# Slot schedule for the last retention head, and for loading the first output-projection operands (M1 and M4), during the final gate GEMM

A Trainium2 kernel in Tile, reviewed for correctness before it was run.

## The reference

~~~python
import math
import jax, jax.numpy as jnp
from jax import lax
import numpy as np
D_MODEL = 2048
BATCH = 1
SEQ = 256
DEPTH = 2
GRID_W = 64
CTX_LEN = 256
N_MIXERS = 2
N_RET_LAYERS = (DEPTH + 1) // 2
N_ATTN_LAYERS = DEPTH // 2
RET_HEADS = 8
RET_DK = D_MODEL // RET_HEADS
RET_DV = 2 * RET_DK
RET_CHUNK = 128
RET_QK_W = RET_HEADS * RET_DK
RET_V_W = RET_HEADS * RET_DV
RET_IN = 2 * RET_QK_W + 2 * RET_V_W
ATTN_HEADS = 16
ATTN_KV_HEADS = 4
ATTN_HEAD_DIM = D_MODEL // ATTN_HEADS
ATTN_GROUP = ATTN_HEADS // ATTN_KV_HEADS
WINDOW = 128
ATTN_BLOCK = 128
ATTN_Q_W = ATTN_HEADS * ATTN_HEAD_DIM
ATTN_KV_W = ATTN_KV_HEADS * ATTN_HEAD_DIM
ATTN_IN = 2 * ATTN_Q_W + 2 * ATTN_KV_W
ROPE_BASE = 10000.0
EPS = 1e-6
NEG_INF = -1e30
kernel_name = 'hybrid_retention_swa_prefix_dit'
def _rms_norm(x, gain):
    xf = x.astype(jnp.float32)
    y = xf * lax.rsqrt(jnp.mean(xf * xf, axis=-1, keepdims=True) + EPS)
    return (y * gain.astype(jnp.float32)).astype(x.dtype)
def _rope_axis(x, pos):
    n2 = x.shape[-1] // 2
    inv = ROPE_BASE ** (-jnp.arange(n2, dtype=jnp.float32) / n2)
    ang = pos.astype(jnp.float32)[:, None] * inv[None, :]
    cos, sin = jnp.cos(ang), jnp.sin(ang)
    xf = x.astype(jnp.float32)
    x1, x2 = xf[..., :n2], xf[..., n2:]
    return jnp.concatenate([x1 * cos - x2 * sin, x1 * sin + x2 * cos], axis=-1).astype(x.dtype)
def _rope_2d(x, row, col):
    half = x.shape[-1] // 2
    return jnp.concatenate([_rope_axis(x[..., :half], row), _rope_axis(x[..., half:], col)], axis=-1)
def _heads(t, n, d):
    b, l, _ = t.shape
    return t.reshape(b, l, n, d).transpose(0, 2, 1, 3)
def _retention_chunked(q, k, v, log_gamma, s0, inclusive):
    b, h, l, dk = q.shape
    dv = v.shape[-1]
    n = l // RET_CHUNK
    qc = q.reshape(b, h, n, RET_CHUNK, dk)
    kc = k.reshape(b, h, n, RET_CHUNK, dk)
    vc = v.reshape(b, h, n, RET_CHUNK, dv)
    idx = jnp.arange(RET_CHUNK, dtype=jnp.float32)
    diff = idx[:, None] - idx[None, :]
    allowed = (diff >= 0) if inclusive else (diff > 0)
    lg = log_gamma[:, None, None]
    decay = jnp.where(allowed[None], jnp.exp(lg * jnp.maximum(diff, 0.0)[None]), 0.0)
    scores = jnp.einsum('bhnid,bhnjd->bhnij', qc, kc) * decay[None, :, None]
    inner = jnp.einsum('bhnij,bhnjv->bhniv', scores, vc)
    q_w = jnp.exp(log_gamma[:, None] * (idx + 1.0)[None])[None, :, None, :, None]
    k_w = jnp.exp(log_gamma[:, None] * (RET_CHUNK - 1.0 - idx)[None])[None, :, None, :, None]
    chunk_decay = jnp.exp(log_gamma * RET_CHUNK)[None, :, None, None]
    xs = (jnp.moveaxis(qc * q_w, 2, 0), jnp.moveaxis(kc * k_w, 2, 0), jnp.moveaxis(vc, 2, 0))
    def step(state, blk):
        qb, kb, vb = blk
        out = jnp.einsum('bhid,bhdv->bhiv', qb, state)
        state = chunk_decay * state + jnp.einsum('bhjd,bhjv->bhdv', kb, vb)
        return state, out
    s_fin, cross = lax.scan(step, s0, xs)
    out = inner + jnp.moveaxis(cross, 0, 2)
    return out.reshape(b, h, l, dv), s_fin
def _retention_bidir(q, k, v, lg_f, lg_b, s0_f, s0_b):
    o_f, s_f = _retention_chunked(q, k, v, lg_f, s0_f, True)
    flip = lambda t: jnp.flip(t, axis=2)
    o_b, s_b = _retention_chunked(flip(q), flip(k), flip(v), lg_b, s0_b, False)
    return o_f + flip(o_b), s_f, s_b
def _retention_mixer(h_lat, h_ctx, w_in, logit_f, logit_b, norm_gain, w_out, row, col, with_ctx_out):
    lg_f = jax.nn.log_sigmoid(logit_f.astype(jnp.float32))
    lg_b = jax.nn.log_sigmoid(logit_b.astype(jnp.float32))
    def project(h):
        p = h @ w_in
        q = _heads(p[..., :RET_QK_W], RET_HEADS, RET_DK).astype(jnp.float32) * (RET_DK ** -0.5)
        k = _heads(p[..., RET_QK_W:2 * RET_QK_W], RET_HEADS, RET_DK).astype(jnp.float32)
        v = _heads(p[..., 2 * RET_QK_W:2 * RET_QK_W + RET_V_W], RET_HEADS, RET_DV).astype(jnp.float32)
        g = p[..., 2 * RET_QK_W + RET_V_W:]
        return q, k, v, g
    def finish(o, g):
        b, h, l, dv = o.shape
        on = o * lax.rsqrt(jnp.mean(o * o, axis=-1, keepdims=True) + EPS)
        on = on.transpose(0, 2, 1, 3).reshape(b, l, h * dv) * norm_gain.astype(jnp.float32)
        return (on.astype(g.dtype) * jax.nn.silu(g)) @ w_out
    q_c, k_c, v_c, g_c = project(h_ctx)
    q_l, k_l, v_l, g_l = project(h_lat)
    q_l = _rope_2d(q_l, row, col)
    k_l = _rope_2d(k_l, row, col)
    b = h_lat.shape[0]
    zeros = jnp.zeros((b, RET_HEADS, RET_DK, RET_DV), jnp.float32)
    o_c, s_f, s_b = _retention_bidir(q_c, k_c, v_c, lg_f, lg_b, zeros, zeros)
    o_l, _, _ = _retention_bidir(q_l, k_l, v_l, lg_f, lg_b, s_f, s_b)
    y_l = finish(o_l.astype(jnp.float32), g_l).astype(h_lat.dtype)
    y_c = finish(o_c, g_c).astype(h_ctx.dtype) if with_ctx_out else None
    return y_l, y_c
def _attn_out(o, g, w_out):
    b, _, _, l, _ = o.shape
    o = o.transpose(0, 3, 1, 2, 4).reshape(b, l, ATTN_Q_W)
    return (o * jax.nn.silu(g)) @ w_out
def _attention_mixer(h_lat, h_ctx, w_in, q_gain, k_gain, sink, w_out, row, col, with_ctx_out):
    qd, kvd = ATTN_Q_W, ATTN_KV_W
    scale = ATTN_HEAD_DIM ** -0.5
    sink_g = sink.astype(jnp.float32).reshape(ATTN_KV_HEADS, ATTN_GROUP)
    p_l = h_lat @ w_in
    q_l = _rms_norm(_heads(p_l[..., :qd], ATTN_HEADS, ATTN_HEAD_DIM), q_gain)
    k_l = _rms_norm(_heads(p_l[..., qd:qd + kvd], ATTN_KV_HEADS, ATTN_HEAD_DIM), k_gain)
    v_l = _heads(p_l[..., qd + kvd:qd + 2 * kvd], ATTN_KV_HEADS, ATTN_HEAD_DIM)
    g_l = p_l[..., qd + 2 * kvd:]
    q_l = _rope_2d(q_l, row, col)
    k_l = _rope_2d(k_l, row, col)
    b, _, l, _ = q_l.shape
    q_l = q_l.reshape(b, ATTN_KV_HEADS, ATTN_GROUP, l, ATTN_HEAD_DIM)
    p_c = h_ctx @ (w_in if with_ctx_out else w_in[:, qd:qd + 2 * kvd])
    off = qd if with_ctx_out else 0
    k_c = _rms_norm(_heads(p_c[..., off:off + kvd], ATTN_KV_HEADS, ATTN_HEAD_DIM), k_gain)
    v_c = _heads(p_c[..., off + kvd:off + 2 * kvd], ATTN_KV_HEADS, ATTN_HEAD_DIM)
    n_ctx = k_c.shape[2]
    nb = l // ATTN_BLOCK
    qb = q_l.reshape(b, ATTN_KV_HEADS, ATTN_GROUP, nb, ATTN_BLOCK, ATTN_HEAD_DIM)
    def band(t):
        tp = jnp.pad(t, ((0, 0), (0, 0), (ATTN_BLOCK, ATTN_BLOCK), (0, 0)))
        tp = tp.reshape(b, ATTN_KV_HEADS, nb + 2, ATTN_BLOCK, ATTN_HEAD_DIM)
        return jnp.concatenate([tp[:, :, :-2], tp[:, :, 1:-1], tp[:, :, 2:]], axis=3)
    kb, vb = band(k_l), band(v_l)
    s_win = jnp.einsum('bkgnid,bknjd->bkgnij', qb, kb).astype(jnp.float32) * scale
    s_ctx = jnp.einsum('bkgnid,bkcd->bkgnic', qb, k_c).astype(jnp.float32) * scale
    i_idx = jnp.arange(ATTN_BLOCK)[None, :, None]
    j_idx = jnp.arange(3 * ATTN_BLOCK)[None, None, :]
    n_idx = jnp.arange(nb)[:, None, None]
    q_pos = n_idx * ATTN_BLOCK + i_idx
    k_pos = n_idx * ATTN_BLOCK - ATTN_BLOCK + j_idx
    valid = (jnp.abs(q_pos - k_pos) <= WINDOW) & (k_pos >= 0) & (k_pos < l)
    s_win = jnp.where(valid, s_win, NEG_INF)
    sink_col = jnp.broadcast_to(sink_g[None, :, :, None, None, None], s_win.shape[:-1] + (1,))
    probs = jax.nn.softmax(jnp.concatenate([s_win, s_ctx, sink_col], axis=-1), axis=-1)
    p_win = probs[..., :3 * ATTN_BLOCK].astype(vb.dtype)
    p_ctx = probs[..., 3 * ATTN_BLOCK:3 * ATTN_BLOCK + n_ctx].astype(v_c.dtype)
    o_l = (jnp.einsum('bkgnij,bknjd->bkgnid', p_win, vb)
           + jnp.einsum('bkgnic,bkcd->bkgnid', p_ctx, v_c))
    o_l = o_l.reshape(b, ATTN_KV_HEADS, ATTN_GROUP, l, ATTN_HEAD_DIM)
    y_l = _attn_out(o_l, g_l, w_out)
    y_c = None
    if with_ctx_out:
        q_c = _rms_norm(_heads(p_c[..., :qd], ATTN_HEADS, ATTN_HEAD_DIM), q_gain)
        q_c = q_c.reshape(b, ATTN_KV_HEADS, ATTN_GROUP, n_ctx, ATTN_HEAD_DIM)
        s_c = jnp.einsum('bkgid,bkcd->bkgic', q_c, k_c).astype(jnp.float32) * scale
        sink_c = jnp.broadcast_to(sink_g[None, :, :, None, None], s_c.shape[:-1] + (1,))
        p_c_attn = jax.nn.softmax(jnp.concatenate([s_c, sink_c], axis=-1), axis=-1)[..., :n_ctx]
        o_c = jnp.einsum('bkgic,bkcd->bkgid', p_c_attn.astype(v_c.dtype), v_c)
        y_c = _attn_out(o_c, p_c[..., qd + 2 * kvd:], w_out)
    return y_l, y_c
def setup_inputs(seed: int = 0) -> dict:
    key = jax.random.key(seed)
    ks = jax.random.split(key, 20)
    f32 = jnp.float32
    def nrm(k, shape, s):
        return jax.random.normal(k, shape, f32) * s
    e = 5.0 + jnp.arange(RET_HEADS, dtype=f32)
    gamma_logit = jnp.log1p(-jnp.exp2(-e)) + e * math.log(2.0)
    return {
        'x': nrm(ks[0], (BATCH, SEQ, D_MODEL), 1.0),
        'c': nrm(ks[1], (BATCH, D_MODEL), 1.0),
        'ctx': nrm(ks[2], (BATCH, CTX_LEN, D_MODEL), 1.0),
        'c_ctx': nrm(ks[3], (D_MODEL,), 1.0),
        'norm_gain': 1.0 + nrm(ks[4], (DEPTH, D_MODEL), 0.1),
        'ada_w': nrm(ks[5], (DEPTH, D_MODEL, 3 * D_MODEL), 0.5 * D_MODEL ** -0.5),
        'ada_b': nrm(ks[6], (DEPTH, 3 * D_MODEL), 0.01),
        'ret_w_in': nrm(ks[7], (N_RET_LAYERS, D_MODEL, RET_IN), D_MODEL ** -0.5),
        'ret_decay_logit_fwd': gamma_logit[None] + nrm(ks[8], (N_RET_LAYERS, RET_HEADS), 0.1),
        'ret_decay_logit_bwd': gamma_logit[None] + nrm(ks[9], (N_RET_LAYERS, RET_HEADS), 0.1),
        'ret_norm_gain': 1.0 + nrm(ks[10], (N_RET_LAYERS, RET_V_W), 0.1),
        'ret_w_out': nrm(ks[11], (N_RET_LAYERS, RET_V_W, D_MODEL), RET_V_W ** -0.5),
        'attn_w_in': nrm(ks[12], (N_ATTN_LAYERS, D_MODEL, ATTN_IN), D_MODEL ** -0.5),
        'attn_q_gain': 1.0 + nrm(ks[13], (N_ATTN_LAYERS, ATTN_HEAD_DIM), 0.1),
        'attn_k_gain': 1.0 + nrm(ks[14], (N_ATTN_LAYERS, ATTN_HEAD_DIM), 0.1),
        'attn_sink': nrm(ks[15], (N_ATTN_LAYERS, ATTN_HEADS), 0.5),
        'attn_w_out': nrm(ks[16], (N_ATTN_LAYERS, ATTN_Q_W, D_MODEL), ATTN_Q_W ** -0.5),
    }
def reference(x, c, ctx, c_ctx, norm_gain, ada_w, ada_b, ret_w_in, ret_decay_logit_fwd,
              ret_decay_logit_bwd, ret_norm_gain, ret_w_out, attn_w_in, attn_q_gain,
              attn_k_gain, attn_sink, attn_w_out):
    l = x.shape[1]
    rows = l // GRID_W
    row = jnp.repeat(jnp.arange(rows, dtype=jnp.int32), GRID_W)
    col = jnp.tile(jnp.arange(GRID_W, dtype=jnp.int32), rows)
    c_act = jax.nn.silu(c)
    cc_act = jax.nn.silu(c_ctx)
    for i in range(DEPTH):
        j = i // N_MIXERS
        with_ctx_out = i < DEPTH - 1
        mod_l = c_act @ ada_w[i] + ada_b[i]
        mod_c = cc_act @ ada_w[i] + ada_b[i]
        sh_l, sc_l, gt_l = jnp.split(mod_l, 3, axis=-1)
        sh_c, sc_c, gt_c = jnp.split(mod_c, 3, axis=-1)
        h_l = _rms_norm(x, norm_gain[i]) * (1 + sc_l[:, None]) + sh_l[:, None]
        h_c = _rms_norm(ctx, norm_gain[i]) * (1 + sc_c) + sh_c
        if i % N_MIXERS == 0:
            y_l, y_c = _retention_mixer(h_l, h_c, ret_w_in[j], ret_decay_logit_fwd[j],
                                        ret_decay_logit_bwd[j], ret_norm_gain[j], ret_w_out[j],
                                        row, col, with_ctx_out)
        else:
            y_l, y_c = _attention_mixer(h_l, h_c, attn_w_in[j], attn_q_gain[j], attn_k_gain[j],
                                        attn_sink[j], attn_w_out[j], row, col, with_ctx_out)
        x = x + gt_l[:, None] * y_l
        if with_ctx_out:
            ctx = ctx + gt_c * y_c
    return x
_drawn_inputs = setup_inputs
def setup_inputs(seed=0):
    import zlib
    import numpy as np
    out = dict(_drawn_inputs(seed))
    spreads = {}
    factors = {'ada_b': 5.403,
     'ret_norm_gain': 2.837,
     'attn_q_gain': 8.0,
     'attn_k_gain': 8.0,
     'attn_sink': 8.0}
    for name, (base, spread) in spreads.items():
        noise = np.random.default_rng([zlib.crc32(name.encode()), seed]).standard_normal(out[name].shape)
        drawn = base * np.exp(spread * noise) if base else spread * noise
        out[name] = __import__('jax').numpy.asarray(drawn.astype(out[name].dtype))
    for name, factor in factors.items():
        out[name] = (out[name] * factor).astype(out[name].dtype)
    return out
~~~

## The kernel before

This version gave wrong values:

~~~text
output 0 (1, 256, 2048): relative error 3.443e-01 (under 2e-2 is asked for); farthest at (0, 83, 1640): -4.445373058319092 for -0.13594815135002136
~~~

Parts that the change does not touch are left out, as marked.

~~~python
import math
from contextlib import ExitStack
import numpy as np
import concourse.bass as bass
import concourse.tile as tile
from concourse import mybir
from concourse.masks import make_identity
from concourse._compat import with_exitstack
F32 = mybir.dt.float32
F32R = mybir.dt.float32r
BF16 = mybir.dt.bfloat16
AF = mybir.ActivationFunctionType
ALU = mybir.AluOpType
AX = mybir.AxisListType
PSUM = bass.MemoryType.PSUM
DRAM = bass.MemoryType.DRAM
D = 2048
KB = 16
T = 512
L = 256
H = 8
EPS = 1e-6
LOG2E = 1.4426950408889634
GAP1, GAP2 = 5, 2
ORDER = "q0 g0 q1 g1 q2 g2 q3 g3".split()
PUMP = 2
ORDER4 = ("X0 Z0 X1 Z1 X2 Z2 X3 Z3", "Y0 Z0 Y1 Z1 Y2 Z2 Z3 Y3", "Y0 Y1 Y2 Y3", "X0 Y0 X1 Y1 X2 Y2 X3 Y3")
ORDER2 = ("X0 Z0 X1 Z1", "Y0 Z0 Z1 Y1", "Y0 Y1", "X0 Y0 X1 Y1")
ASCALE = 128.0 ** -0.5
C_T1, C_T2 = 0, 128
C_EXPN = 256
C_MASK = C_EXPN + 64
C_END = C_MASK + 256
V_C = 0
V_NG = V_C + 32
V_AB = V_NG + 32
V_LGT = V_AB + 96
V_SEL = V_LGT + 16
V_RG = V_SEL + 2
V_SINK = V_RG + 32
V_QG = V_SINK + 16
V_KG = V_QG + 128
V_END = V_KG + 128
@with_exitstack
def backbone(ctx: ExitStack, tc, xT_d, w0_d, wo0_d, w1_d, wo1_d, adaS_d, adaB_d,
             vec_d, cst_d, ropeR_d, ropeA_d, out_d, dbg=None):
    nc = tc.nc
    P = 128
    const = ctx.enter_context(tc.tile_pool(name="const", bufs=1))
    strm = ctx.enter_context(tc.tile_pool(name="strm", bufs=1))
    r1 = ctx.enter_context(tc.tile_pool(name="r1", bufs=1))
    ps_acc = ctx.enter_context(tc.tile_pool(name="ps_acc", bufs=5, space=PSUM))
    ps_m = ctx.enter_context(tc.tile_pool(name="ps_m", bufs=3, space=PSUM))
    dram = ctx.enter_context(tc.tile_pool(name="dram", bufs=1, space=DRAM))
    def acc_tile():
        return ps_acc.tile([P, 512], F32, name="acc", tag="acc")
    def m_tile():
        return ps_m.tile([P, 512], F32, name="pm", tag="pm")
    vec = const.tile([P, V_END], F32, name="vec")
    nc.sync.dma_start(out=vec[:, :V_RG], in_=vec_d[:, :V_RG])
    cst = const.tile([P, C_END], F32, name="cst")
    ident = const.tile([P, P], F32, name="ident")
    make_identity(nc, ident)
    ones = const.tile([P, 1], F32, name="ones")
    nc.vector.memset(ones, 1.0)
    two = const.tile([P, 1], F32, name="two")
    nc.vector.memset(two, 2.0)
    sixt = const.tile([P, 1], F32, name="sixt")
    nc.vector.memset(sixt, 1.0 / 16)
    mhalf = const.tile([P, 1], F32, name="mhalf")
    nc.vector.memset(mhalf, -0.5)
    cact = const.tile([P, KB, 2], F32, name="cact")
    sh0 = const.tile([P, KB, 2], F32, name="sh0")
    gs0 = const.tile([P, KB, 2], F32, name="gs0")
    gt0 = const.tile([P, KB, 2], F32, name="gt0")
    sh1 = const.tile([P, KB, 2], F32, name="sh1")
    gs1 = const.tile([P, KB, 2], F32, name="gs1")
    gt1 = const.tile([P, KB, 2], F32, name="gt1")
    gam = const.tile([P, 8, 8], F32, name="gam")
    gam16 = const.tile([P, 8, 8], F32, name="gam16")
    lg2 = const.tile([P, 16], F32, name="lg2")
    pin_t = const.tile([P, 1], F32, name="pin_t")
# ... lines 83 to 85 left out
    hT_h = r1.tile([P, KB, T], F32R, name="hT_h")
# ... lines 87 to 99 left out
    def load_raw(src):
        t = strm.tile([P, 2, 512], F32, name="wraw", tag="wraw", bufs=5)
# ... lines 102 to 105 left out
    def split_w(raw):
        wh = strm.tile([P, 2, 512], F32R, name="wh", tag="wh", bufs=3)
        wl = strm.tile([P, 2, 512], F32R, name="wl", tag="wl", bufs=3)
# ... lines 109 to 117 left out
    def gemm_ws(w_d, chunk, nkp, moving, n, hook=None, pre=None, tail=1):
        accs = [acc_tile()[:, :n] for _ in range(4)]
        w = {}
        for kp in range(nkp):
            if pre is not None:
                pre(kp)
            w[kp] = load_w(w_d[chunk, kp])
# ... lines 125 to 130 left out
            for j in range(4):
                for kb in [2 * k + k2 for k in kps for k2 in range(2)]:
                    wh, wl = w[kb // 2]
                    js = slice(j * P, (j + 1) * P)
                    mm3(accs[j], (wh[:, kb % 2, js], wl[:, kb % 2, js]), moving(kb),
                        start=(kb == 0), stop=(kb == 2 * nkp - 1))
            if hook is not None:
                hook()
        return accs
    def gemm_ws2(w_d, chunk, nkp, s, hook=None, pre=None, tail=1):
        accs = [acc_tile() for _ in range(4)]
        w = {}
        for kp in range(nkp):
            if pre is not None:
                pre(kp)
            w[kp] = load_w(w_d[chunk, kp])
# ... lines 147 to 160 left out
            for js_ in ([range(4)] if kp < nkp - 1 else [[j] for j in range(4)]):
                for lo in range(2):
                    passes(js_, lo)
            if hook is not None:
                hook()
        return accs
    def gemm_ts(w_d, chunk, nkp, stat, ntok, hook=None, pre=None):
        accs = [acc_tile() for _ in range(ntok)]
        for kp in range(nkp):
            if pre is not None:
                pre(kp)
            wh, wl = load_w(w_d[chunk, kp])
            for t in range(ntok):
                for k2 in range(2):
                    kb = 2 * kp + k2
                    mm3(accs[t], stat(kb, t), (wh[:, k2, :], wl[:, k2, :]),
                        start=(kb == 0), stop=(kb == 2 * nkp - 1))
            if hook is not None:
                hook()
        return accs
# ... lines 181 to 189 left out
    def rms_scale(pool, ssq_ps, n, inv_n):
        ms = pool.tile([P, n], F32, name="ms", tag=f"ms{n}", bufs=3)
        if not isinstance(ssq_ps, list):
            ssq_ps = [ssq_ps]
        nc.vector.tensor_scalar(out=ms, in0=ssq_ps[0], scalar1=inv_n, scalar2=EPS,
# ... lines 195 to 198 left out
        rs = pool.tile([P, n], F32, name="rs", tag=f"rs{n}", bufs=3)
# ... lines 200 to 213 left out
    def token_rstd(pool, parts, blocks=(0, 4), between=None):
        b0, b1 = blocks
        rs = rstd_columns(pool, parts, b0, b1, 1.0 / D)
        bp = m_tile()
        if between is not None:
            behind = between()
        with tc.issue_after(behind) if between is not None else ExitStack():
            return rstd_rows(rs, bp, b0, b1)
    def modulate(t, kb, sh, dst, kinds=(0, 1)):
# ... lines 223 to 243 left out
    def pump(n=1):
        for _ in range(n):
            if tasks and getattr(tasks[0], "need", None) not in missing:
                tasks.pop(0)()
    uB_d = dram.tile([7, H, P, 2, L], F32, name="uB_d")
    wS_d = dram.tile([4, 4, 4, P, 4, 256], F32, name="wS_d")
    SUMS = (((1, 0), (1, 1)), ((1, 0), (0, 0)), ((0, 0), (0, 1)), ((0, 1), (1, 1)))
# ... lines 251 to 265 left out
    x1_d = dram.tile([KB, P, L], F32, name="x1_d")
    v_d = dram.tile([H, P, 4, 512], F32, name="v_d")
    g_d = dram.tile([H, P, 4, 512], F32, name="g_d")
    qk_d = dram.tile([H - 1, P, 4, 512], F32, name="qk_d")
    pow_d = dram.tile([H, 255], F32, name="pow_d")
    skew_d = dram.tile([H, P * 255], F32, name="skew_d")
    gamT_d = dram.tile([2, 4, H, P], F32, name="gamT_d")
    crow_d = dram.tile([2, D], F32, name="crow_d")
    adap_cm = tc.tile_pool(name="adap", bufs=1, side="right")
    adap = adap_cm.__enter__()
    pb_cm = tc.tile_pool(name="pb", bufs=1, side="right")
    pb = pb_cm.__enter__()
    def wide(tag, name, bufs=1):
        return pb.tile([P, 512], F32, name=name, tag=tag, bufs=bufs)
    xl = vec[:, V_LGT:V_LGT + 16]
    def sm(nm):
        return pb.tile([P, 16], F32, name=nm, tag=nm)
    def decay_exp():
        ax, e = sm("ax"), sm("e")
        nc.vector.tensor_scalar(out=ax, in0=xl, scalar1=-1.0, scalar2=None, op0=ALU.mult)
        nc.vector.tensor_tensor(out=ax, in0=ax, in1=xl, op=ALU.max)
        nc.vector.tensor_scalar(out=ax, in0=ax, scalar1=-LOG2E, scalar2=None, op0=ALU.mult)
        nc.gpsimd.tensor_tensor(out=e, in0=two.to_broadcast([P, 16]), in1=ax, op=ALU.pow)
# ... lines 289 to 311 left out
    with tc.tile_pool(name="pa", bufs=1) as pa:
        x01 = pa.tile([P, 2, T], F32, name="x01")
        xp = [x01] + [r1.tile([P, 2, T], F32, name="xp", tag=f"hl{k}") for k in range(1, 8)]
        ssq2 = strm.tile([P, 2, 512], F32, name="ssq2", tag="wl", bufs=3)
        sqb = pa.tile([P, 2, 2, 512], F32, name="sqb", tag="sg")
# ... lines 317 to 321 left out
        ab1 = const.tile([P, KB], F32, name="ab1")
# ... lines 323 to 325 left out
        def after():
            return tc.issue_after(pe[0]) if pe[0] is not None else ExitStack()
        warm = m_tile()
        def keep_warm(src, n=512):
# ... lines 330 to 350 left out
        def strip_load(u, gs_=range(4)):
            kbs = units[u]
            n = 256 * len(kbs)
            for g in gs_:
                t = pa.tile([P, 4, 512], F32, name="araw", tag="araw", bufs=7).rearrange("p j c -> p (j c)")[:, :4 * n]
# ... lines 356 to 377 left out
        def modulation(u, rB):
# ... lines 379 to 392 left out
            else:
                tv = pb.tile([P, 2, 2, 2], F32, name="tv", tag="tv", bufs=2)
# ... lines 395 to 405 left out
            if kbs[0] % 2 == 0:
                hl[kbs[0] // 2] = r1.tile([P, 2, T], F32R, name="hl", tag=f"hl{kbs[0] // 2}")
            for kb in kbs:
                last = modulate(ht[kb], kb, sh0,
                                lambda s: (hT_h[:, kb, s * L:(s + 1) * L], h_l(kb)[:, s * L:(s + 1) * L]))
            return last
        qk0 = [acc_tile() for _ in range(4)]
        qk1 = pa.tile([P, 4, 512], F32, name="qk1", tag="sg")
# ... lines 414 to 439 left out
        def crow_rows():
            crT = pb.tile([P, 32], F32, name="crT", tag="crT")
            cT = pb.tile([32, P], F32, name="cT", tag="cT")
# ... lines 443 to 458 left out
        w[0] = [strm.tile([P, 2, 512], F32R, name=nm, tag=nm, bufs=3) for nm in ("wh", "wl")]
# ... lines 460 to 492 left out
        for u in range(2, 9):
# ... lines 494 to 520 left out
            if u == 7:
# ... lines 522 to 524 left out
                gT = pb.tile([P, P], F32, name="gT", tag="dd")
# ... lines 526 to 541 left out
    def stash(h, accs):
        for i in range(2):
            t = strm.tile([P, 2, 512], F32, name="wraw", tag="wraw", bufs=5)
# ... lines 545 to 548 left out
    def ada_parts(where, parts, ntk):
        for layer, kind in parts:
            part = 3 * layer + kind - 2
            asum = const.tile([P, 2, KB, ntk], F32, name="asum", tag=f"asum{ntk}")
            for q in range(2):
                pool, tags = where()
                crow = [pool.tile([P, 1024], F32, name="crow", tag=g) for g in tags[:ntk]]
# ... lines 556 to 559 left out
                for kb in range(KB):
                    raw = load_raw(adaB_d[16 * part + kb, q].rearrange("p (a c) -> p a c", a=2))
                    for t in range(ntk):
                        flat = raw.rearrange("p a c -> p (a c)")
                        junk = pool.tile([P, 1024], BF16, name="ajunk", tag="ajunk") if t < ntk - 1 else flat
# ... lines 565 to 573 left out
                yield "end"
    ada_home = [lambda: (adap, ("crow0", "crow1"))]
    jobs = ada_parts(lambda: ada_home[0](), ((0, 2), (1, 0), (1, 1)), 2)
    sums = sum_jobs()
    def ada_step(n=1):
# ... lines 579 to 585 left out
    with tc.tile_pool(name="ph", bufs=1) as ph:
        S = [ph.tile([P, 8, 2, L], F32R, name=f"S{i}") for i in range(4)]
        def half(j):
            return (slice(0, L), slice(L, T))[j]
        def stat_jobs():
            def t2(i):
                return ph.tile([P, 2, 2, L], F32, name="vt", tag=f"T{i}")
# ... lines 593 to 609 left out
        class Unit:
# ... lines 611 to 619 left out
            def load(self, g, m, kp):
                for b in {"X0": (11,), "Z0": (11, 12), "Y1": (22,), "Z1": (22,), "Y2": (11,), "X3": (21,),
                          "Y3": (21,)}[f"{m}{g}"]:
                    if (g, b, kp) not in self.raws:
                        self.raws[g, b, kp] = load_raw(self.piece(b, kp))
            def form(self, g, m, kp):
                raws, vt = self.raws, self.vt
                pool = nc.gpsimd.tensor_tensor
                if (g, m) == (0, "Z"):
                    vt[kp] = ph.tile([P, 2, 512], F32, name="vt", tag=f"T{kp if self.n == 4 else kp + 2 * (self.h % 2)}")
# ... lines 630 to 640 left out
            def mm(self, g, m, kp):
# ... lines 642 to 649 left out
                def op(k):
                    if i is not None:
                        return S[i][:, k, 0, :], S[i][:, k, 1, :]
                    kb, c = 8 * kh + k, half(th)
# ... lines 654 to 661 left out
                else:
                    wh, wl = (x.rearrange("p a (k c) -> p (a k) c", k=2) for x in (wh, wl))
                    for t in range(2):
                        ts = slice(t * P, t * P + P)
                        for k4 in range(4):
                            first, end = new and (kp, k4) == (0, 0), last and k4 == 3
                            mh, ml = op(4 * kp + k4)
                            if i is not None:
                                nc.tensor.matmul(acc[t], lhsT=wh[:, k4, ts],
                                                 rhs=S[i][:, 4 * kp + k4].rearrange("p a t -> p (a t)"),
# ... lines 672 to 684 left out
            def tile(self, nm):
                return ph.tile([P, 2, 512], F32, name=nm, tag=nm)
            def join(self, g, m):
# ... lines 688 to 691 left out
                if (g, m) == (0, "X"):
                    self.q1 = self.tile("q1")
                    each(lambda t, a: nc.scalar.copy(self.q1[:, t], a))
                elif (g, m) == (0, "Z"):
                    self.e = self.tile("e")
                    each(lambda t, a: comb(self.e[:, t], a, self.q1[:, t], ALU.add))
                elif (g, m) == (1, "Z"):
                    self.f = self.tile("f")
                    each(lambda t, a: comb(self.f[:, t], a, self.q1[:, t], ALU.add))
                elif (g, m) == (1, "Y"):
                    each(lambda t, a: comb(self.f[:, t], a, self.f[:, t], ALU.add))
                    self.store(0, 1, self.f)
                elif (g, m) == (3, "X"):
                    x = self.tile("f")
                    each(lambda t, a: nc.scalar.copy(x[:, t], a))
                    self.store(0, 0, x)
                elif (g, m) == (2, "Y"):
                    each(lambda t, a: comb(self.e[:, t], a, self.e[:, t], ALU.add))
                    self.store(1, 1, self.e)
                elif (g, m) == (3, "Y"):
                    each(lambda t, a: comb(self.q1[:, t], a, self.q1[:, t], ALU.add))
                    self.store(1, 0, self.q1)
            def store(self, i, j, t):
# ... lines 715 to 749 left out
    pb_cm = tc.tile_pool(name="pb", bufs=1, side="right")
    pb = pb_cm.__enter__()
    r2 = ctx.enter_context(tc.tile_pool(name="r2", bufs=1))
    r2_h = r2.tile([P, 11, T], F32R, name="r2_h")
    r2_l = r2.tile([P, 11, T], F32R, name="r2_l")
    top = {}
    def open_top(name):
        top["cm"] = tc.tile_pool(name=name, bufs=1)
# ... lines 758 to 760 left out
    def open_slots(name):
        open_top(name)
        top["h"] = top["pool"].tile([P, 5, T], F32R, name=name + "_h")
        top["l"] = top["pool"].tile([P, 5, T], F32R, name=name + "_l")
# ... lines 765 to 769 left out
    sgp_cm = tc.tile_pool(name="sgp", bufs=1)
    sgp = sgp_cm.__enter__()
    M1, M4, M3, M6, M7, M2, M5 = range(7)
    R_, T_, h_, H_ = ([(n, i) for i in range(k)] for n, k in (("R", 10), ("T", 5), ("h", 8), ("H", 8)))
    home = {M4: R_[0:8], M1: R_[8:10] + T_ + H_[7:8], M5: h_, M7: R_[0:8], M2: R_[8:10] + T_ + H_[7:8],
            M3: h_, M6: R_[0:8]}
    units = {}
    def unit(m, u):
        if (m, u) not in units:
# ... lines 779 to 783 left out
            else:
                t = (r1 if n == "H" else top["pool"]).tile([P, 2, T], F32R, name="bop",
# ... lines 786 to 789 left out
    def raw_tile():
        i = ring[ring_n[0] % len(ring)]
        ring_n[0] += 1
        if i is None:
            return strm.tile([P, 2, 512], F32, name="wraw", tag="wraw", bufs=5)
        n, i = i
        return (r1 if n == "H" else top["pool"]).tile([P, 2, 512], F32, name="wraw",
                                                      tag=f"hl{i}" if n == "H" else f"t{i}")
    def prep(m, us):
        raw = raw_tile().rearrange("p h (f t) -> p h f t", f=2)
        nc.sync.dma_start(out=raw[:, :len(us)], in_=uB_d[m, us[0]:us[-1] + 1].rearrange("h p f t -> p h f t"))
# ... lines 801 to 803 left out
    if True:
        ropeR = pb.tile([P, 2, 68], F32, name="ropeR")
# ... lines 806 to 817 left out
        def qk_evac(ps, i, base):
# ... lines 819 to 821 left out
            sw = pb.tile([P, L], F32, name="sw", tag="sw", bufs=2)
            nc.scalar.copy(sw[0:64], ps[64:128, 0:L])
            nc.scalar.copy(sw[64:128], ps[0:64, 0:L])
            t1 = pb.tile([P, L], F32, name="t1", tag="t1", bufs=2)
# ... lines 826 to 831 left out
        def decays(h):
            rows = pb.tile([P, 512], F32, name="rows", tag="rows", bufs=2)
# ... lines 834 to 836 left out
            dd = pb.tile([P, P], F32, name="dd", tag="dd", bufs=2)
            nc.scalar.dma_start(out=dd, in_=skew_d[h, 127:127 + P * 254].rearrange("(p x) -> p x", x=254)[:, 0:P])
            return rows, dd
        def scores(h, base, kb, rows, dd):
            if True:
# ... lines 842 to 848 left out
                pt = pb.tile([P, T], F32, name="pt", tag="pt", bufs=2)
                o = 0
                if kb >= 2:
                    d2 = pb.tile([P, L], F32, name="d2", tag="d2", bufs=2)
# ... lines 853 to 855 left out
                                                   scalar=gam[:, 2 + kb - 2, h:h + 1], in1=d2,
                                                   op0=ALU.mult, op1=ALU.add)
                    nc.vector.scalar_tensor_tensor(out=pt[:, 0:L], in0=sp[:, 0:L], scalar=1.0 / 16,
                                                   in1=d2, op0=ALU.mult, op1=ALU.mult)
                    o = L
                k = kb % 2
                dg = slice(o + k * P, o + k * P + P)
                of = slice(o + (1 - k) * P, o + (1 - k) * P + P)
                nc.vector.scalar_tensor_tensor(out=pt[:, dg], in0=sp[:, dg], scalar=1.0 / 16,
                                               in1=dd, op0=ALU.mult, op1=ALU.mult)
                col = gam16[:, 3, h:h + 1] if k == 0 else gam16[:, 6, h:h + 1]
                row = rows[:, 0:P] if k == 0 else rows[:, 384:512]
                nc.vector.scalar_tensor_tensor(out=pt[:, of], in0=sp[:, of], scalar=col,
                                               in1=row, op0=ALU.mult, op1=ALU.mult)
                sl, po = p_loc(kb)
                split(slot_h(sl)[:, po:po + nq], slot_l(sl)[:, po:po + nq], pt[:, :nq])
        def output(h, f, sg, ssq, gated):
            op = m_tile()
            fs = slice(f * P, (f + 1) * P)
            for n, kb in enumerate((2, 3, 0, 1)):
                sl, po = p_loc(kb)
                nq = T if kb >= 2 else L
                mm3(op[:, :nq], (slot_h(4 + kb)[:, fs], slot_l(4 + kb)[:, fs]),
                    (slot_h(sl)[:, po:po + nq], slot_l(sl)[:, po:po + nq]), start=(n == 0), stop=(n == 3))
            sq = ssq if f == 0 else pb.tile([P, T], F32, name="osq", tag="ue", bufs=2)
            nc.scalar.activation(sq, op, AF.Square)
            if gated:
                nc.vector.tensor_tensor(out=sg[f // 2][:, f % 2], in0=op, in1=sg[f // 2][:, f % 2], op=ALU.mult)
            else:
                nc.scalar.copy(sg[f // 2][:, f % 2], op)
            if f:
                nc.gpsimd.tensor_tensor(out=ssq, in0=ssq, in1=sq, op=ALU.add)
        def spill(h, f, sg, bp):
            fb = 4 * h + f
            nc.vector.scalar_tensor_tensor(out=sg[f // 2][:, f % 2], in0=sg[f // 2][:, f % 2], scalar=rg[:, fb:fb + 1], in1=bp,
                                           op0=ALU.mult, op1=ALU.mult)
        def parts(h, u, to=None):
            a, b, c, d = (u[k][:, :, L * t:L * t + L] for k in range(2) for t in range(2))
            for m, x, y, op in ((M4, a, c, ALU.subtract), (M1, a, d, ALU.add), (M6, a, b, ALU.add),
                                (M7, c, d, ALU.add), (M3, b, d, ALU.subtract)):
                ue = pb.tile([P, 2, L], F32, name="ue", tag="ue", bufs=2)
                now = to is not None and m in (M1, M4)
                (nc.vector if now else nc.gpsimd).tensor_tensor(out=ue, in0=x, in1=y, op=op)
                if now:
                    split(to[m][:, :, 0:L], to[m][:, :, L:T], ue)
                else:
                    (nc.gpsimd if h == H - 2 else nc.scalar).dma_start(out=uB_d[m, h], in_=ue)
            for m, x in ((M2, a), (M5, d)):
                nc.scalar.dma_start(out=uB_d[m, h], in_=x)
        rd = {}
        def output_tasks(h, get, gated=True, outs=None):
            st = {}
            def first(f):
                if f == 0:
                    st["ssq"] = pb.tile([P, T], F32, name="ossq", tag="ossq")
                output(h, f, get(), st["ssq"], gated)
            def norm():
                st["rs"] = rstd_columns(pb, [st["ssq"]], 0, 4, 1.0 / 512)
            def last(f):
                if f == 0:
                    st["bp"] = rstd_rows(st["rs"], m_tile(), 0, 4)
                for i in range(2):
                    spill(h, f + i, get(), st["bp"])
                if f and gated:
                    parts(h, get())
            for f in (0, 2):
                outs.append(lambda f=f: (first(f), first(f + 1)))
            outs.append(norm)
            for f in (0, 2):
                outs.append(lambda f=f: last(f))
        qkr, sgs = {}, {}
        def qk_tiles(h):
            qkr[h] = [top["pool"].tile([P, 2, 512], F32, name="qkr", tag=f"t{i}") for i in range(2)]
            return qkr[h]
        heads = (0, 1, 3, 4, 2, 5, 6, 7)
        slots = {}
        def sg_tiles(p):
            return [(top["pool"], sgp)[p % 2].tile([P, 2, 512], F32, name="sg", tag=f"t{2 + i}") for i in range(2)]
        def fetch(p):
            h = heads[p]
            rd[h] = decays(h)
            sgs[h] = sg_tiles(p)
            if h < H - 1:
                for i, t in enumerate(qk_tiles(h)):
                    nc.sync.dma_start(out=t, in_=qk_d[h, :, 2 * i:2 * i + 2])
                for i, t in enumerate(sgs[h]):
                    nc.sync.dma_start(out=t, in_=g_d[h, :, 2 * i:2 * i + 2])
        def evac(h, i):
            for k in (i, 2 + i):
                qk_evac(qkr[h][k // 2][:, k % 2], k, 0)
        def at(n, *fs):
            slots.setdefault(n, []).extend(fs)
        for p, h in enumerate(heads):
            b, outs = 6 * p, []
            got = 0 if h < 3 else 8 * (h - 2)
            output_tasks(h, lambda h=h: sgs[h], gated=h < H - 1, outs=outs)
            at(max(b - 3, got, 0), lambda p=p: fetch(p))
            for i in range(2):
                at(max(b - 1 + i, got + (h < H - 1), 0), lambda h=h, i=i: evac(h, i))
            for i in (1, 0):
                at(b + 1 - i, lambda h=h, i=i: v_load(h, i))
            for i in range(4):
                at(b + 2 + i // 2, lambda h=h, i=i: scores(h, 0, (2, 3, 0, 1)[i], *rd[h]))
            for i, f in zip((4, 5, 6, 7, 7), outs):
                at(b + i, f)
        for u in range(2, 7):
            at(39 + u, lambda u=u: prep(M1, [u]))
        for u in range(7):
            at(41 + u if u < 5 else 46, lambda u=u: prep(M4, [u]))
            if u < 2:
                at(46, lambda u=u: prep(M1, [u]))
        def next_slot():
            for f in slots.pop(state["n"], []):
                f()
            state["n"] += 1
        def hook():
            next_slot()
            n = state["n"]
            next(sums, None)
            ada_step(1 + n % 2)
        for h in range(3, H):
            accs = gemm_ws(w0_d, 3 * h, 8, h_mov, T, hook=hook)
            if h < H - 1:
                stash(h, accs)
            else:
                for i, t in enumerate(qk_tiles(h)):
                    for k in range(2):
                        nc.scalar.copy(t[:, k], accs[2 * i + k])
        accs = gemm_ws(w0_d, 3 * H - 1, 8, h_mov, T, hook=next_slot, tail=2)
        sg = sgs[H - 1]
        while slots:
            next_slot()
        for f in range(4):
            z = pb.tile([P, T], F32, name="z", tag="pt", bufs=2)
            nc.scalar.activation(z, accs[f], AF.Silu)
            nc.vector.tensor_tensor(out=sg[f // 2][:, f % 2], in0=sg[f // 2][:, f % 2], in1=z, op=ALU.mult)
        parts(H - 1, sg, {m: unit(m, H - 1) for m in (M1, M4)})
        if dbg:
            dbg("gt0", gt0), dbg("sh1", sh1), dbg("gs1", gs1), dbg("gt1", gt1)
            dbg("uT", uT_d)
    ada_rest()
    sgp_cm.__exit__(None, None, None)
    pb_cm.__exit__(None, None, None)
    adap_cm.__exit__(None, None, None)
    ring[:] = [None, H_[0], None, H_[1], None, H_[2], H_[3]]
    with tc.tile_pool(name="pc", bufs=1, side="right") as pc:
        x1 = pc.tile([P, KB, T], F32, name="x1")
        ssq = pc.tile([P, T], F32, name="ssq1")
        rB = pc.tile([P, T], F32, name="rB1")
        lat, cx = slice(0, L), slice(L, T)
        tmp = r1.tile([P, 2, 2, L], F32, name="tmp", tag="hl4")
        ngt = pc.tile([P, 8], F32, name="ngt")
        class Homes:
            @staticmethod
            def tile(shape, dt, name, tag):
                return (pc if tag == "ajunk" else r1).tile(shape, dt, name=name, tag=tag)
        ada_home[0] = lambda: (Homes, ("hl5", "hl6"))
        def quarter(src, r, kq):
            t = raw_tile()
            nc.sync.dma_start(out=t.rearrange("p a t -> p (a t)"),
                              in_=src[r, kq].rearrange("p k c -> p (k c)"))
            return t
        def piece(accs, w, m, kq):
            wh, wl = (x.rearrange("p a (k c) -> p (a k) c", k=2) for x in w)
            for js in ([[0, 1]] if kq < 3 else [[0], [1]]):
                for lo in range(2):
                    for j in js:
                        for k in range(4):
                            b = unit(m, 2 * kq + k // 2)[:, k % 2, :]
                            wk = (wl if lo else wh)[:, k, j * P:(j + 1) * P]
                            if lo:
                                last_pe[0] = nc.tensor.matmul(accs[j][:, 0:L], lhsT=wk, rhs=b[:, 0:L], start=False,
                                                              stop=(kq == 3 and k == 3)).ins
                            else:
                                nc.tensor.matmul(accs[j], lhsT=wk, rhs=b, start=(kq == 0 and k == 0), stop=False)
        def merged(out, acc, neg=False):
            if neg:
                nc.scalar.activation(out, acc[:, L:T], AF.Copy, scale=-1.0)
                nc.vector.scalar_tensor_tensor(out=out, in0=acc[:, 0:L], scalar=-1.0, in1=out,
                                               op0=ALU.mult, op1=ALU.add)
            else:
                nc.scalar.copy(out, acc[:, L:T])
                nc.vector.tensor_tensor(out=out, in0=acc[:, 0:L], in1=out, op=ALU.add)
        def square(kb, c):
            if kb == 0:
                nc.scalar.activation(ssq[:, c], x1[:, kb, c], AF.Square)
            elif kb == KB - 1:
                nc.scalar.activation(rB[:, c], x1[:, kb, c], AF.Square)
            else:
                sq = m_tile()
                nc.scalar.activation(sq[:, c], x1[:, kb, c], AF.Square)
                nc.vector.tensor_tensor(out=ssq[:, c], in0=ssq[:, c], in1=sq[:, c], op=ALU.add)
        def tokens(kbs, s):
            xr = raw_tile()
            nc.sync.dma_start(out=xr[:, :, 0:L], in_=xT_d[:, kbs[0]:kbs[-1] + 1, (lat, cx)[s]])
            return xr
        def residual(kbs, s, xr=None):
            c = (lat, cx)[s]
            if xr is None:
                xr = tokens(kbs, s)
            for i, kb in enumerate(kbs):
                g = ngt[:, kb:kb + 1] if kb < 8 and s == 0 else gt0[:, kb, s:s + 1]
                nc.vector.scalar_tensor_tensor(out=x1[:, kb, c], in0=x1[:, kb, c], scalar=g,
                                               in1=xr[:, i, 0:L], op0=ALU.mult, op1=ALU.add)
                if s == 0:
                    nc.scalar.dma_start(out=x1_d[kb], in_=x1[:, kb, lat])
                if s == 0 or kb < 8:
                    square(kb, c)
        def stage(ms, weights, done, hook):
            for r in range(4):
                accs = {m: [(m_tile if m == M1 else acc_tile)() for _ in range(2)] for m in ms}
                n1, n2 = slice(2 * r, 2 * r + 2), slice(8 + 2 * r, 10 + 2 * r)
                for kq in range(4):
                    for m, w in zip(ms, weights(r, kq)):
                        piece(accs[m], w, m, kq)
                        if kq == 3:
# ... lines 1072 to 1075 left out
        def single(m, src, done, hook):
            def weights(r, kq):
                yield split_w(quarter(src, r, kq))
            stage((m,), weights, lambda r, m, *a: done(r, *a), hook)
        def two(r):
            return [2 * r, 2 * r + 1]
# ... lines 1082 to 1086 left out
        def done1(r, m, accs, n1, n2):
            for j in range(2):
                merged(x1[:, 8 + 2 * r + j, lat if m == M4 else cx], accs[j], neg=True)
            if m == M1:
                comb(x1[:, n1, lat], x1[:, n2, cx], x1[:, n2, lat], ALU.add)
        def hook1(r, kq):
            if kq == 1:
                prep(M5, two(r))
        def done_m5(r, accs, n1, n2):
            for j in range(2):
                merged(x1[:, 2 * r + j, cx], accs[j])
            comb(x1[:, n1, lat], x1[:, n1, lat], x1[:, n1, cx], ALU.add)
        def hook_m5(r, kq):
            if kq % 2:
                prep((M7, M2)[kq // 2], two(r))
        def done_m7(r, accs, n1, n2):
            for j in range(2):
# ... lines 1104 to 1106 left out
        def hook_m7(r, kq):
            if r == 0 and kq == 0:
                nc.vector.tensor_scalar(out=ngt, in0=gt0[:, 0:8, 0], scalar1=-1.0, scalar2=None, op0=ALU.mult)
            if kq == 1:
                prep(M3, two(r))
            if r and kq == 2:
                residual(two(r - 1), 0)
# ... lines 1114 to 1119 left out
        def hook_m2(r, kq):
            if kq == 1:
                prep(M6, two(r))
            if kq == 2:
                residual(two(r + 3), 0)
        stage((M4, M1), weights1, done1, hook1)
        single(M5, wS_d[2], done_m5, hook_m5)
        single(M7, wS_d[3], done_m7, hook_m7)
# ... lines 1128 to 1130 left out
        tmp4 = top["pool"].tile([P, 2, 2, L], F32, name="tmp", tag="t4")
# ... lines 1132 to 1144 left out
        def modulate1(kb, s):
            modulate(x1[:, kb, :], kb, sh1, lambda s: (h1(kb, s)[:, 0], h1(kb, s)[:, 1]), (s,))
        def latents(kb):
            if kb % 2 == 0:
                hl[kb // 2] = r1.tile([P, 2, T], F32R, name="hl", tag=f"hl{kb // 2}")
# ... lines 1150 to 1153 left out
        def hook36(r, kq):
# ... lines 1155 to 1160 left out
            if kq in (1, 2):
                xrs[kq] = tokens(two(r + 4 * (kq - 1)), 1)
            for kb in range(16 * max(n - 2, 0) // 14, 16 * max(n - 1, 0) // 14):
                latents(kb)
        def weights36(r, kq):
# ... lines 1166 to 1204 left out
    ada1_cm = tc.tile_pool(name="ada1", bufs=1)
    ada1_pool = ada1_cm.__enter__()
    ada1 = ada_parts(lambda: (ada1_pool, ("crow0",)), ((1, 2),), 1)
    ada1_n = [0]
    def ada1_hook():
# ... lines 1210 to 1216 left out
    with tc.tile_pool(name="pe", bufs=1, side="right") as pe:
        ropeA = pe.tile([P, 2, 2, P], F32, name="ropeA")
        nc.sync.dma_start(out=ropeA, in_=ropeA_d)
        sgT = pe.tile([P, KB, L], F32, name="sgT")
        nsink = pe.tile([P, 16], F32, name="nsink")
# ... lines 1222 to 1224 left out
        gtab = [ropeA, pe.tile([P, 2, 2, P], F32, name="ktab")]
        for i in (1, 0):
            tb, gv = gtab[i], gains[i]
            gsw = pe.tile([P, P], F32, name="gsw", tag="nsw", bufs=2)
# ... lines 1229 to 1235 left out
        def head_norm(ps, gain, tab, dst_h, dst_l):
# ... lines 1237 to 1239 left out
            ss = pe.tile([P, 4], F32, name="nss", tag="nss", bufs=2)
            nc.vector.reduce_sum(ss, sq, axis=AX.X)
            rs = rms_scale(pe, ss, 4, 1.0 / P)
            t1 = pe.tile([P, 4, P], F32, name="nt1", tag="nt1", bufs=2)
# ... lines 1244 to 1246 left out
            else:
                sw = pe.tile([P, 4, P], F32, name="nsw", tag="nsw", bufs=2)
# ... lines 1249 to 1283 left out
        def attend(c, t):
            s = 8 + 2 * (c % 2) + t
            st = {}
            def score(j):
                if j == 0:
                    st["prob"] = pe.tile([P, 4, 512], F32, name="prob", tag="prob")
                    for nm_ in ("nm", "sm", "es"):
                        st[nm_] = pe.tile([P, 4], F32, name=nm_, tag=nm_, bufs=2)
# ... lines 1292 to 1298 left out
                mx = pe.tile([P, 1], F32, name="mx", tag="mx", bufs=3)
# ... lines 1300 to 1323 left out
            def output():
# ... lines 1325 to 1329 left out
                ut = pe.tile([P, 4, P], F32, name="ut", tag="nt1", bufs=2)
# ... lines 1331 to 1335 left out
            for j in range(4):
                tasks.append(lambda j=j: score(j))
            tasks.append(normalise)
            tasks.extend([lambda: None] * GAP1)
            for kb in range(4):
                tasks.append(lambda kb=kb: turn(kb))
            tasks.extend([lambda: None] * GAP2)
            output.need = c
            tasks.append(output)
# ... lines 1345 to 1356 left out
        for g in range(4):
            accs = gemm_ws2(wo1_d, g, 8, 1, pre=(lambda kp: pump(5 if kp < 6 else 100)) if g == 0 else None,
                            tail=1 if g < 3 else 2)
            for j in range(4):
                kb = 4 * g + j
                if j == 0:
                    if g == 0:
                        xo = pe.tile([P, 4, 512], F32, name="xo", tag="prob").rearrange("p (s j) t -> p s (j t)", s=2)
# ... lines 1365 to 1373 left out
                half = pe.tile([P, 4, P], F32, name="half", tag=("nsw", "nt1")[j % 2], bufs=2).rearrange("p h f -> p (h f)")[:, :L]
# ... lines 1375 to 1381 left out
def _rope_tables(n2):
    inv = (np.float32(10000.0) ** (-np.arange(n2, dtype=np.float32) / np.float32(n2))).astype(np.float32)
    rows = np.repeat(np.arange(4, dtype=np.float32), 64)
    cols = np.tile(np.arange(64, dtype=np.float32), 4)
# ... lines 1386 to 1413 left out
def _layout(i):
# ... lines 1415 to 1445 left out
    a["vec"] = np.ascontiguousarray(np.concatenate([
        c2, colform(i["norm_gain"]), colform(i["ada_b"]),
        rep(i["ret_decay_logit_fwd"]), rep(i["ret_decay_logit_bwd"]),
        np.tile(np.eye(32, 2, dtype=np.float32), (4, 1)), colform(i["ret_norm_gain"]),
# ... lines 1450 to 1452 left out
_ORDER = ["xT", "w0", "wo0", "w1", "wo1", "adaS", "adaB", "vec", "cst", "ropeR", "ropeA"]
def kernel(**inputs):
# ... lines 1455 to 1459 left out
    args = [nc.dram_tensor(f"in_{k}", arrays[f"in_{k}"].shape, mybir.dt.from_np(arrays[f"in_{k}"].dtype),
                           kind="ExternalInput").ap() for k in _ORDER]
    args.append(nc.dram_tensor("out_T", (16, 128, 256), F32, kind="ExternalOutput").ap())
# ... lines 1463 to 1468 left out
~~~

## The change

The change compresses head 7's work so that most of it runs inside the last `gemm_ws`: evacuation at slots 40 and 41, all scores at 42, outputs at 43 and 44, then normalisation and scaling. The `prep` calls for M1 and M4 are moved to slots where their home storage has become free. The `R` homes are filled only once head 7 has finished with those parts of `r2_h`/`r2_l`, and the `T` homes once the `qkr` and `sg` tiles are released. This should remove the overwriting in the old schedule while still hiding the operand loads behind the GEMM.

~~~diff
--- before.py
+++ after.py
@@ -947,24 +947,23 @@
             slots.setdefault(n, []).extend(fs)
         for p, h in enumerate(heads):
             b, outs = 6 * p, []
             got = 0 if h < 3 else 8 * (h - 2)
-            output_tasks(h, lambda h=h: sgs[h], gated=h < H - 1, outs=outs)
+            late = h == H - 1
+            output_tasks(h, lambda h=h: sgs[h], gated=not late, outs=outs)
             at(max(b - 3, got, 0), lambda p=p: fetch(p))
             for i in range(2):
-                at(max(b - 1 + i, got + (h < H - 1), 0), lambda h=h, i=i: evac(h, i))
+                at(40 + i if late else max(b - 1 + i, got + 1, 0), lambda h=h, i=i: evac(h, i))
             for i in (1, 0):
                 at(b + 1 - i, lambda h=h, i=i: v_load(h, i))
             for i in range(4):
-                at(b + 2 + i // 2, lambda h=h, i=i: scores(h, 0, (2, 3, 0, 1)[i], *rd[h]))
-            for i, f in zip((4, 5, 6, 7, 7), outs):
+                at(b + (0 if late else 2 + i // 2), lambda h=h, i=i: scores(h, 0, (2, 3, 0, 1)[i], *rd[h]))
+            for i, f in zip((1, 2, 3, 4, 5) if late else (4, 5, 6, 7, 7), outs):
                 at(b + i, f)
-        for u in range(2, 7):
-            at(39 + u, lambda u=u: prep(M1, [u]))
-        for u in range(7):
-            at(41 + u if u < 5 else 46, lambda u=u: prep(M4, [u]))
-            if u < 2:
-                at(46, lambda u=u: prep(M1, [u]))
+        for u, n in zip((6, 2, 3, 4, 5, 0, 1), (40, 42, 43, 44, 45, 45, 45)):
+            at(n, lambda u=u: prep(M1, [u]))
+        for u, n in zip(range(7), (43, 43, 45, 45, 46, 46, 46)):
+            at(n, lambda u=u: prep(M4, [u]))
         def next_slot():
             for f in slots.pop(state["n"], []):
                 f()
             state["n"] += 1
~~~

## The check

The check is the build for the chip, then a run in the instruction-level simulator with its race detector on. The run must end, and the outputs must be finite and agree with the reference within bounds. The ways it can end:

A. it passes
B. a data race: two accesses to the same memory (SBUF, PSUM or DRAM) that nothing orders, a PSUM bank conflict among them
C. a semaphore race: a wait that different increments can meet, or an increment or clear that is not ordered with a wait and can change what the wait sees
D. deadlock or hang: instructions wait on each other for ever, whether the build finds the cycle, the simulator stops, or the run times out
E. NaN or inf turns up in an output or on the way
F. wrong values: finite, but they differ from the reference by more than the check allows
G. a read of memory that was never written or still holds another tile's data, or an access out of bounds
H. the build refuses the kernel: no space, an operand or instruction that the hardware rules do not allow, or a check of the builder such as low-precision accumulation
I. the chip stops the program with an error

## The review, before the run

**Slot clock.** `hook` runs eight times for each of heads 3 to 7, so slots 0–39 belong to those GEMMs and slot 40 opens the final one. `while slots: next_slot()` drains whatever remains. Within a slot, functions run in the order of their `at` calls, so head tasks come before the `prep` calls.

**Head 7 (b = 42).**
- `fetch` and the first `evac` are at 40, and the second `evac` is at 41. `qkr[7]` is filled from `accs` before slot 40. Head 6 finished its scores at 38 and 39, so the q/k slots are free.
- `scores` are all at 42, after both evacuations. They write the P slots, which head 6 last reads in its outputs at 40 and 41.
- `v_load` is at 42 and 43, after those same reads. In slot 43 `v_load(7, 0)` is appended before head 7's first output.
- `ossq` has one buffer. Head 6's `norm` at 42 precedes head 7's allocation at 43.
- Outputs finish at 44, `norm` is at 45, and the scaling is at 46 and 47.

**R homes (views of `r2_h`/`r2_l`).** These are slices of a live tile, so emission order decides the contents. The old code wrote M4 units from slot 41 while head 7 still used the region, which accounts for finite wrong values. Now M4 units 0 and 1 go in at 43. They should lie within the q/k slots, last read at 42; the exact mapping is in omitted lines. M4 units 2–6 and M1 units 0 and 1 go in at 45 or 46, after the last output at 44. This is safe.

**T homes.** M1 unit 2 takes `t0` at 42 and unit 3 takes `t1` at 43, after `evac` at 41. Units 4 and 5 take `t2` and `t3` at 44 and 45, after head 6's `sg` is last read at 43. Unit 6 takes `t4`, which no visible head tile uses. Slot release gives no cycle.

**Source of each load.** `prep` reads `uB_d[m, us[0]:us[-1] + 1]`. The second index is the head, because `parts` writes `out=uB_d[m, h]`. The last emission of `parts` must therefore precede the load:
- heads 0, 1, 3, 4, 2 and 5 sit at p = 0..5, so `parts` is at 7, 13, 19, 25, 31 and 37. Every load of these is at 42 or later, so they are safe;
- head 7 is written straight into its units by `parts(H - 1, sg, ...)` and needs no load;
- head 6 sits at p = 6 with b = 36. It is not `late`, so its tasks are at 40, 41, 42, 43 and 43, and `parts(6)` is emitted in the last of these, at slot 43.

M4 unit 6 is loaded at 46, which is safe. M1 unit 6 is not: `zip((6, 2, 3, 4, 5, 0, 1), (40, 42, ...))` pairs unit 6 with slot 40. That load is emitted three slots before anything writes `uB_d[M1, 6]`. The old code loaded it at 45.

Tile builds dependencies from the order of emission, so it sees a read followed by a write and makes the store wait for the load. There is no race and no deadlock. The load takes bytes that no instruction has written; `uB_d` is a single-buffer DRAM tile whose other heads were written separately.

The simulator holds NaN there. `prep` splits the raw tile into the hi and lo halves of `unit(M1, 6)`. `units` caches that unit and the visible code never reloads it. `piece` streams it as `rhs` for every M1 accumulator, so all four row groups of M1 become NaN. `done1` merges these into `x1`, which feeds both token halves and the output.

This pairing deserves the least trust. The slot matches when `t4` is free, but not when head 6's data exists. The remaining doubt is whether the tool reports the unwritten read itself or the NaN it yields.

**Other points.** PSUM use is unchanged in kind: four `acc` banks are held, and `m_tile` rotates in emission order. The arithmetic is untouched.

Chances: A 5%, B 2%, C 1%, D 3%, E 53%, F 7%, G 27%, H 1%, I 1%.

Forecast: E

## The result

The version produced NaN or inf.

~~~text
NonfiniteError: uB_d_100 has 65536 nan elements, 100%
~~~

## The repair

A later version passed the same check. Against the failing version:

~~~diff
--- before.py
+++ after.py
@@ -953,19 +953,19 @@
             at(max(b - 3, got, 0), lambda p=p: fetch(p))
             for i in range(2):
                 at(40 + i if late else max(b - 1 + i, got + 1, 0), lambda h=h, i=i: evac(h, i))
             for i in (1, 0):
                 at(b + 1 - i, lambda h=h, i=i: v_load(h, i))
             for i in range(4):
                 at(b + (0 if late else 2 + i // 2), lambda h=h, i=i: scores(h, 0, (2, 3, 0, 1)[i], *rd[h]))
             for i, f in zip((1, 2, 3, 4, 5) if late else (4, 5, 6, 7, 7), outs):
                 at(b + i, f)
-        for u, n in zip((6, 2, 3, 4, 5, 0, 1), (40, 42, 43, 44, 45, 45, 45)):
+        for u, n in zip((2, 3, 4, 5, 6, 0, 1), (42, 42, 44, 44, 44, 45, 45)):
             at(n, lambda u=u: prep(M1, [u]))
         for u, n in zip(range(7), (43, 43, 45, 45, 46, 46, 46)):
             at(n, lambda u=u: prep(M4, [u]))
         def next_slot():
             for f in slots.pop(state["n"], []):
                 f()
             state["n"] += 1
         def hook():
             next_slot()
~~~

## Why

**The fault.** Scratch for head 6 is loaded before it is stored. The faulty line is the new pairing:

`for u, n in zip((6, 2, 3, 4, 5, 0, 1), (40, 42, 43, 44, 45, 45, 45)):`

It puts `prep(M1, [6])` in slot 40. `prep` reads `uB_d[m, us[0]:us[-1] + 1]`, and that second index is a head, since `parts` stores with `out=uB_d[m, h]`.

**When head 6 is stored.**
- In `heads = (0, 1, 3, 4, 2, 5, 6, 7)`, head 6 is at p = 6, so b = 36.
- `late` is false for it, so its five output tasks use the offsets (4, 5, 6, 7, 7) and fall in slots 40, 41, 42, 43 and 43.
- `parts(h, get())` is called only in `last(f)` with `f` non-zero, which is the fifth task. The store of `uB_d[M1, 6]` is therefore emitted in slot 43.

`next_slot` pops slots in rising number, so the load precedes the store by three slots. This holds wherever the GEMM places its hooks.

**How the message arises.** Tile orders accesses by the order in which the code emits them. Here it sees a read and then a write, so the later store has to wait for the load. Nothing makes the load wait for the store. The load takes bytes that no instruction has written, which the simulator fills with NaN.

One `uB_d[m, h]` block is `[P, 2, L]`, or 128 × 2 × 256 = 65536 elements. The message gives exactly that number, at 100%. The full tensor has 7 × 8 such blocks, so the count fits one head of one operand. Among these loads only M1 unit 6 precedes its store: heads 0 to 5 are stored by slot 37, no load of them comes before 42, and M4 unit 6 is loaded at 46.

**The repair.** Unit 6 of M1 moves from slot 40 to slot 44, by

`for u, n in zip((2, 3, 4, 5, 6, 0, 1), (42, 42, 44, 44, 44, 45, 45)):`

The store is now emitted first, and Tile makes the load wait for it. This cures the cause, because the load then receives head 6's real operand. The repaired version passed.

The same line moves unit 3 from 43 to 42 and unit 5 from 45 to 44. Both become earlier, and their sources (heads 3 and 5) were stored long before, so neither move bears on the NaN. Units 2, 4, 0 and 1 keep their slots. The M4 pairing, and the `late` schedule of head 7 on the lines around it, are unchanged and passed.

**What stays open.** The message names the scratch tensor and says nothing of the output, so how far the NaN would have spread is not shown. The number 100 in the tensor's name cannot be tied to anything printed. The cause of the earlier version's wrong values is not isolated either: the run shows only that the new head 7 schedule together with the corrected load slots gives the right result.

## On a chip

It would also do harm on a chip: by the code, the load of `uB_d[M1, 6]` precedes the only store shown of those bytes, so head 6's M1 operand would be whatever the DRAM scratch held, and M1 feeds `x1` through `done1`. The probable outcome is wrong numbers without an error; this rests on the code, and no run on a chip is shown.

## The review in hindsight

The forecast and the cause were both right. The deciding step was to treat the second index of `uB_d` as a head and check every load against the slot of that head's `parts`. Heads 0 to 5 were closed by slot 37, M4 unit 6 by slot 46, and only M1 unit 6 was left, at 40 against 43. The review also saw that the slot suited the destination `t4` but not the source data, and that Tile would raise no race or deadlock over it.

Two statements went further than the run shows. "which accounts for finite wrong values" is given as settled, although the mapping of the `R` homes is in omitted lines and no run isolates it. The path of NaN through `done1` into the output is reasoned from code, while the tool reported the scratch tensor itself. Counting 128 × 2 × 256 elements for the block would have predicted the reported number.

## What to carry to other kernels

When prefetches are rescheduled, check two times for each load: when its destination is free and when its source has been stored. A load moved ahead of its store may raise neither a race nor a deadlock under Tile, since the order of emission turns it into a read that the store must wait for. If the source is scratch indexed by work item, and items run in a permuted order, list the store slot of each item and compare it with each load. An element count in a NaN message can be matched against one block's shape to see whether one whole block is meant; the slots then have to show which.
